# A change to a kernel

A Trainium2 kernel in raw Bass for eight cores. Each change is traced through the code before it is run; then its result is given, and at the end why.

## The inputs

From the reference program:

~~~python
D_MODEL = 2048
BATCH = 4
SEQ = 2048
DEPTH = 1
N_META = 16
S5_WIDTH = 1024
S5_GROUP = 16
S5_GROUPS = S5_WIDTH // S5_GROUP
S5_STATE = 64
N_DIR = 2
CONV_WIDTH = 1024
CONV_K = 3
FFN_HIDDEN = ((math.ceil(8 * D_MODEL / 3) + 255) // 256) * 256
IN_COLS = S5_WIDTH + 3 * CONV_WIDTH + 2 * D_MODEL
RMS_EPS = 1e-6
DT_MIN = 1e-3
DT_MAX = 1e-1
LAM_RE_MAX = -1e-4
kernel_name = 'hybrid_s5_shortconv_gated_encoder_block'
def setup_inputs(seed: int = 0) -> dict:
    key = jax.random.key(seed)
    ks = jax.random.split(key, 32)
    f32 = jnp.float32
    G, P, Q = S5_GROUPS, S5_STATE, S5_GROUP
    def nrm(k, shape, scale):
        return jax.random.normal(k, shape, f32) * scale
    x = nrm(ks[0], (BATCH, SEQ, D_MODEL), 1.0)
    meta = nrm(ks[1], (N_META, D_MODEL), 1.0)
    g_mix_pre = 1.0 + nrm(ks[2], (DEPTH, D_MODEL), 0.02)
    g_mix_post = 1.0 + nrm(ks[3], (DEPTH, D_MODEL), 0.02)
    g_ffn_pre = 1.0 + nrm(ks[4], (DEPTH, D_MODEL), 0.02)
    g_ffn_post = 1.0 + nrm(ks[5], (DEPTH, D_MODEL), 0.02)
    w_in = nrm(ks[6], (DEPTH, D_MODEL, IN_COLS), D_MODEL ** -0.5)
    gate_b = nrm(ks[7], (DEPTH, 2 * D_MODEL), 0.01)
    n_idx = jnp.arange(P, dtype=f32)
    lam_re = -0.5 + nrm(ks[8], (DEPTH, N_DIR, G, P), 0.01)
    lam_im = math.pi * n_idx + nrm(ks[9], (DEPTH, N_DIR, G, P), 0.01)
    log_dt = jax.random.uniform(ks[10], (DEPTH, N_DIR, G), f32,
                                math.log(DT_MIN), math.log(DT_MAX))
    b_re = nrm(ks[11], (DEPTH, N_DIR, G, P, Q), (2.0 * Q) ** -0.5)
    b_im = nrm(ks[12], (DEPTH, N_DIR, G, P, Q), (2.0 * Q) ** -0.5)
    c_re = nrm(ks[13], (DEPTH, N_DIR, G, Q, P), (2.0 * P) ** -0.5)
    c_im = nrm(ks[14], (DEPTH, N_DIR, G, Q, P), (2.0 * P) ** -0.5)
    d_skip = nrm(ks[15], (DEPTH, S5_WIDTH), 1.0)
    w_glu = nrm(ks[16], (DEPTH, S5_WIDTH, S5_WIDTH), S5_WIDTH ** -0.5)
    b_glu = nrm(ks[17], (DEPTH, S5_WIDTH), 0.01)
    w_s_up = nrm(ks[18], (DEPTH, S5_WIDTH, D_MODEL), S5_WIDTH ** -0.5)
    conv_w = nrm(ks[19], (DEPTH, CONV_K, CONV_WIDTH), CONV_K ** -0.5)
    conv_b = nrm(ks[20], (DEPTH, CONV_WIDTH), 0.01)
    w_c_up = nrm(ks[21], (DEPTH, CONV_WIDTH, D_MODEL), CONV_WIDTH ** -0.5)
    w_o = nrm(ks[22], (DEPTH, D_MODEL, D_MODEL), D_MODEL ** -0.5)
    w_ffn_in = nrm(ks[23], (DEPTH, D_MODEL, 2 * FFN_HIDDEN), D_MODEL ** -0.5)
    w_ffn_out = nrm(ks[24], (DEPTH, FFN_HIDDEN, D_MODEL), FFN_HIDDEN ** -0.5)
    return {'x': x, 'meta': meta, 'g_mix_pre': g_mix_pre, 'g_mix_post': g_mix_post,
            'g_ffn_pre': g_ffn_pre, 'g_ffn_post': g_ffn_post, 'w_in': w_in, 'gate_b': gate_b,
            'lam_re': lam_re, 'lam_im': lam_im, 'log_dt': log_dt, 'b_re': b_re, 'b_im': b_im,
            'c_re': c_re, 'c_im': c_im, 'd_skip': d_skip, 'w_glu': w_glu, 'b_glu': b_glu,
            'w_s_up': w_s_up, 'conv_w': conv_w, 'conv_b': conv_b, 'w_c_up': w_c_up,
            'w_o': w_o, 'w_ffn_in': w_ffn_in, 'w_ffn_out': w_ffn_out}
~~~

## The kernel

This version passes the check below. Parts that the changes do not touch are left out, as marked.

~~~python
import math
from contextlib import ExitStack
import numpy as np
import ml_dtypes
import concourse.bass as bass
import concourse.mybir as mybir
from concourse.ap import AP
from concourse.bass_utils import run_bass_kernel_spmd
F32 = mybir.dt.float32
BF16 = mybir.dt.bfloat16
I32 = mybir.dt.int32
ALU = mybir.AluOpType
AF = mybir.ActivationFunctionType
D = 2048
NTOK = 1024
NROW = 2080
NCH = 260
FFN = 5632
NFC = FFN // 128
TWO_PI = 2.0 * math.pi
SIN_S = 1.0 - 1e-5
MAGIC = 1.5 * 2.0 ** 23
NCORES = 8
LO = 16512
HI = 229376
NPOS = (130, 258)
HELD = (0, 2, 4)
LATE = (6, 8, 12, 14)
EARLY = (1, 3, 5, 7, 9, 10, 11, 13, 15)
TABLE_SET = {AF.Sqrt: "sqrt", AF.Exp: "exp", AF.Gelu_apprx_tanh: "gelu", AF.Sin: "silu", AF.Tanh: "silu", AF.Silu: "silu"}
def mk(v, dims, off=0):
    return AP(v.tensor, v.offset + off, [list(v.ap[0])] + [list(d) for d in dims])
class Op:
    def __init__(self, idx, eng, fns, cost, deps, prio, dma, slot, table, lag):
        self.idx, self.eng, self.fns, self.cost, self.deps = idx, eng, fns, cost, deps
        self.prio, self.dma, self.slot, self.table, self.lag = prio, dma, slot, table, lag
        self.is_output = False
class Sched:
    ENG = ("pe", "act", "dve", "pool", "sp")
    DMA_RATE = 330e3
    PIECE = 8
    BASE = {"A": 0, "S": 100000, "M": 300000}
    BASE_D = {"pe": 200000, "act": 50000, "dve": 50000, "pool": 50000, "sp": 50000}
    def __init__(self, nc, stack):
        self.nc, self.stack = nc, stack
        self.eng = {"pe": nc.tensor, "act": nc.scalar, "dve": nc.vector, "pool": nc.gpsimd, "sp": nc.sync}
        self.ops = []
        self.last_w, self.readers, self.seen = {}, {}, set()
        self.inherit, self.touch, self.tiles = {}, {}, []
        self.stream = "A"
        self.sub = None
    def tile(self, name, shape, dtype, addr):
        nbytes = int(np.prod(shape[1:])) * (2 if dtype == BF16 else 4)
        lo, hi = addr, addr + nbytes
        assert LO + hi <= HI, ("SBUF overflow", name, hi)
        assert name not in self.touch, name
        self.inherit[name] = [n for (n, a, b) in self.tiles if a < hi and lo < b]
        self.touch[name] = set()
        self.tiles.append((name, lo, hi))
        return self.nc.alloc_sbuf_tensor_at(name, list(shape), dtype, offset=LO + addr)
    def add(self, eng, fns, cost, reads, writes, dma=None, slot=None, table=None, lag=0.0, early=0):
        idx = len(self.ops)
        deps = set()
        for k in list(reads) + list(writes):
            tn = k[0] if isinstance(k, tuple) else k
            if k not in self.seen:
                self.seen.add(k)
                for n in self.inherit.get(tn, ()):
                    deps |= self.touch[n]
            if tn in self.touch:
                self.touch[tn].add(idx)
        for k in reads:
            if k in self.last_w:
                deps.add(self.last_w[k])
            if isinstance(k, tuple) and k[0] == "ps":
                for r in self.readers.get(k, ()):
                    if self.ops[r].eng != eng:
                        deps.add(r)
        for k in writes:
            rd = self.readers.get(k, ())
            deps.update(rd)
            if k in self.last_w and not rd:
                deps.add(self.last_w[k])
        for k in reads:
            self.readers.setdefault(k, []).append(idx)
        for k in writes:
            self.last_w[k] = idx
            self.readers[k] = []
        base = self.BASE_D[eng] if self.stream == "D" else self.BASE[self.stream]
        if eng == "pe" and self.stream == "S":
            base = -50000
        prio = ((base + self.sub if self.sub is not None else base) - early, idx)
        self.ops.append(Op(idx, eng, fns, cost, deps, prio, dma, slot, table, lag))
        return self.ops[-1]
# ... lines 95 to 147 left out
    def emit(self):
        seq = self.order()
        sem = {e: self.stack.enter_context(self.nc.semaphore("s_" + e)) for e in self.ENG}
# ... lines 151 to 154 left out
        def wait(e, src, val):
            if src == e and e == "pe":
                return
            if src not in cnt:
                val = dcnt[src]
            if known[e].get(src, 0) >= val:
                return
            known[e][src] = val
            self.eng[e].wait_ge(sem[src] if src in cnt else dsem[src], val)
        for i in seq:
# ... lines 165 to 172 left out
            if o.dma is not None:
                if o.slot not in dsem:
                    dsem[o.slot] = self.stack.enter_context(self.nc.semaphore("d_" + o.slot))
                    dcnt[o.slot] = 0
                dcnt[o.slot] += 16
                o.fns[0](self.eng[o.eng]).then_inc(dsem[o.slot], 16)
                where[i] = (o.slot, dcnt[o.slot])
            else:
                for f in o.fns:
# ... lines 182 to 185 left out
        for o in self.ops:
            if o.is_output:
                wait("sp", o.slot, 16)
        self.n_sems = len(dsem) + len(cnt)
    def dma(self, q, out, in_, nbytes, slot, reads=(), writes=(), is_output=False, lag=0.0):
        o = self.add(q, [lambda e: e.dma_start(out=out, in_=in_)], 1.0 if q == "pool" else 0.4, reads, writes, dma=nbytes, slot=slot, lag=lag)
        o.is_output = is_output
    def mms(self, items, reads, writes, lag=0.0):
        def one(o, l, r, st, sp):
            return lambda e: e.matmul(o, lhsT=l, rhs=r, start=st, stop=sp)
        n = self.PIECE if self.stream == "D" else len(items)
        for i in range(0, len(items), n):
            part = items[i:i + n]
            self.add("pe", [one(*it[:5]) for it in part], sum(max(0.025, it[5] / 2400.0 + 0.0025) for it in part), reads, writes, lag=lag)
    def transposes(self, items, reads, writes, early=100000):
        def one(o, i, idn):
            return lambda e: e.transpose(out=o, in_=i, identity=idn)
        self.add("pe", [one(*it) for it in items], 0.08 * len(items), reads, writes, early=early)
    def act(self, out, in_, func, n, reads, writes, bias=0.0, scale=1.0, accum=None):
        ap = (not isinstance(bias, float)) + (not isinstance(scale, float))
        cost = 0.19 + 0.09 * ap + n / 1200.0 + (0.19 if accum is not None else 0.0)
        kw = {} if accum is None else {"accum_out": accum}
        if func == AF.Copy and isinstance(scale, float) and scale == 1.0:
            fn = lambda e: e.copy(out=out, in_=in_)
        elif isinstance(bias, float) and bias == 0.0:
            fn = lambda e: e.activation(out=out, in_=in_, func=func, scale=scale, **kw)
        else:
            fn = lambda e: e.activation(out=out, in_=in_, func=func, bias=bias, scale=scale, **kw)
        self.add("act", [fn], cost, reads, writes, table=TABLE_SET.get(func))
    def tt(self, out, a, b, op, n, reads, writes, f=1.0):
        self.add("dve", [lambda e: e.tensor_tensor(out=out, in0=a, in1=b, op=op)], (n * f + 151) / 960.0, reads, writes)
    def stt(self, out, in0, scalar, in1, op0, op1, n, reads, writes):
        self.add("dve", [lambda e: e.scalar_tensor_tensor(out=out, in0=in0, scalar=scalar, in1=in1, op0=op0, op1=op1)],
                 (n + 151) / 960.0, reads, writes)
    def ts(self, out, in0, s1, s2, op0, op1, n, reads, writes, f=0.5):
        if s2 is None:
            fn = lambda e: e.tensor_scalar(out=out, in0=in0, scalar1=s1, scalar2=None, op0=op0)
        else:
            fn = lambda e: e.tensor_scalar(out=out, in0=in0, scalar1=s1, scalar2=s2, op0=op0, op1=op1)
        self.add("dve", [fn], (n * f + 151) / 960.0, reads, writes)
    def scan(self, out, d0, d1, n, reads, writes):
        self.add("dve", [lambda e: e.tensor_tensor_scan(out=out, data0=d0, data1=d1, initial=0.0, op0=ALU.mult, op1=ALU.add)],
                 (2 * n + 151) / 960.0, reads, writes)
    def copy(self, out, in_, n, reads, writes, f=1.0):
        self.add("dve", [lambda e: e.tensor_copy(out=out, in_=in_)], (n * f + 151) / 960.0, reads, writes)
    def memset(self, out, val, reads, writes):
        self.add("dve", [lambda e: e.memset(out, val)], 0.07, reads, writes)
    def fill(self, out, val, reads, writes):
        self.add("pool", [lambda e: e.memset(out, val)], 0.15, reads, writes)
    def recip(self, out, in_, reads, writes):
        self.add("dve", [lambda e: e.reciprocal(out=out, in_=in_)], 0.17, reads, writes)
    def rsum(self, out, in_, reads, writes):
        self.add("dve", [lambda e: e.tensor_reduce(out=out, in_=in_, axis=mybir.AxisListType.X, op=ALU.add)], 0.17, reads, writes)
def build_nc():
    nc = bass.Bass("TRN2", target_bir_lowering=False)
    with ExitStack() as stack:
        S = Sched(nc, stack)
        _program(nc, S)
        S.emit()
    print("model", round(S.model_end, 1), "us,", S.n_sems, "semaphores")
    return nc
def _program(nc, S):
    def din(name, shape, dt=F32):
        return nc.dram_tensor(name, list(shape), dt, kind="ExternalInput").ap()
    def scratch(name, shape, dt):
        return nc.dram_tensor(name, list(shape), dt, kind="Internal").ap()
    xseq = din("xseq", [NROW, D])
# ... lines 253 to 258 left out
    gains_d = din("gains", [4, 128, D])
# ... lines 260 to 266 left out
    out_d = nc.dram_tensor("out", [NTOK, D], F32, kind="ExternalOutput").ap()
# ... lines 268 to 270 left out
    gs_d = scratch("gs_d", [16, 128, NTOK], F32)
    hs_d = scratch("hs_d", [NTOK, D], F32)
    ps = [nc.alloc_psum_tensor("ps%d" % i, [128, 512], F32) for i in range(8)]
    pools = {"s": [0, 1, 2, 3], "a": [4, 5], "t": [6, 7], "d": [4, 5, 6, 7], "all": list(range(8))}
    rr = {"s": 0, "a": 0, "t": 0, "d": 0, "all": 0}
    def bank(p):
        i = pools[p][rr[p] % len(pools[p])]
        rr[p] += 1
        return ps[i], ("ps", i)
    def flat(ap):
        n = len(ap.ap) - 1
        names = "abcdef"[:n]
        return ap.rearrange("p " + " ".join(names) + " -> p (" + " ".join(names) + ")")
    cb = S.tile("cb", [128, 464], BF16, 0)
    kpos = S.tile("kpos", [128, 260], F32, 928)
    vecs = S.tile("vecs", [128, 136], F32, 1984)
    hb = S.tile("hb", [128, 40], F32, 2528)
    small = S.tile("small", [128, 64], F32, 2688)
# ... lines 289 to 292 left out
    V_GB, V_BGLU, V_CW, V_CB, V_DSK = 0, 32, 40, 64, 72
    hT = S.tile("hT", [128, 16, 1026], BF16, 3072)
    XIN = [S.tile("xin%d" % i, [128, D], F32, a) for i, a in enumerate((35904, 44096, 52288, 197248))]
    xslot = lambda i: i if i < 4 else (i - 4) % 3
    gpre = S.tile("gpre", [128, D], F32, 60480)
    XS = [S.tile("xs%d" % i, [128, D], BF16, 68672 + 4096 * i) for i in range(2)]
    slot_of = lambda i: (0, 1, 4, 5)[i % 4] if i < 9 else i % 2 if i < 14 else i % 4
    wus = S.tile("wus", [128, 8, 16, 128], BF16, 76864)
    XSE = [S.tile("xs%d" % (4 + i), [128, D], BF16, 109632 + 4096 * i) for i in range(2)]
    XS = dict(enumerate(XS + [None, None] + XSE))
    hTf = S.tile("hTf", [128, 16, 512], BF16, 109632)
    ubuf = S.tile("ubuf", [128, 8, 8, 130], BF16, 126016)
    uedge = S.tile("uedge", [128, 8, 32], BF16, 142656)
    hTe = S.tile("hTe", [128, 16, 32], BF16, 143168)
    tiles = [("own", t) for t in range(6)] + [("edge", 0)] + [("own", t) for t in range(6, 8)] + [("far", t) for t in range(8)]
    def load_x(i):
        kind, t = tiles[i]
        xb, key = XIN[xslot(i)], ("xin%d" % xslot(i),)
        slot = "xin%d" % xslot(i)
        if kind == "edge":
            S.dma("sp", xb[0:16, :], xseq[0:16, :], 131072, slot, writes=[key + (0,)])
            S.dma("sp", xb[16:32, :], xseq[NROW - 16:NROW, :], 131072, slot, writes=[key + (1,)])
        else:
            r0 = 16 + 128 * t + (1024 if kind == "far" else 0)
            for h in range(2 if i == 3 else 1):
                c = slice(1024 * h, 1024 * h + 1024) if i == 3 else slice(0, D)
                S.dma("sp", xb[:, c], xseq[r0:r0 + 128, c], 524288 if i == 3 else 1048576, slot + "h" * h, writes=[key + (h,)] if i == 3 else [key + (0,), key + (1,)])
    g96 = S.tile("g96", [128, 128], F32, 208320)
    gpt = S.tile("gpt", [128, 128], BF16, 208832)
    expo = S.tile("expo", [128, 18 * 64], F32, 159808)
    lam = S.tile("lam_s", [128, 192], F32, 207552)
# ... lines 324 to 330 left out
    GP = [("gpt", q) for q in range(3)]
# ... lines 332 to 343 left out
    GPRE = [("gpre", w) for w in range(4)]
# ... lines 345 to 349 left out
    def norm(i):
        kind, t = tiles[i]
        P = 32 if kind == "edge" else 128
        xb, xk = XIN[xslot(i)], [("xin%d" % xslot(i), 0), ("xin%d" % xslot(i), 1)]
        xs, sk = XS[slot_of(i)], [("xs%d" % slot_of(i), h) for h in range(2)]
        sc, ck = small[0:P, i:i + 1], ("small", i)
        if i == 3:
            halves = [(h, slice(1024 * h, 1024 * h + 1024)) for h in range(2)]
            for h, c in halves:
                S.act(xs[:, c], xb[:, c], AF.Square, 1024, [xk[h]], [sk[h], ("small", 32 + h)], accum=small[:, 32 + h:33 + h])
            S.tt(sc, small[:, 32:33], small[:, 33:34], ALU.add, 1, [("small", 32), ("small", 33)], [ck])
        else:
            S.act(xs[0:P, :], xb[0:P, :], AF.Square, D, xk + ([("small", 3)] if i == 4 else []), sk + [ck], accum=sc)
        S.act(sc, sc, AF.Sqrt, 1, [ck], [ck], bias=1e-6, scale=1.0 / D)
        S.recip(sc, sc, [ck], [ck])
        if i == 3:
            for h, c in halves:
                S.stt(xs[:, c], xb[:, c], sc, gpre[:, c], ALU.mult, ALU.mult, 1024, [xk[h], ck] + GPRE[2 * h:2 * h + 2], [sk[h]])
        else:
            S.stt(xs[0:P, :], xb[0:P, :], sc, gpre[0:P, :], ALU.mult, ALU.mult, D, xk + [ck] + GPRE, sk)
    def trans(i):
        kind, t = tiles[i]
        xs, sk = XS[slot_of(i)], [("xs%d" % slot_of(i), h) for h in range(2)]
        if kind == "edge":
            pb, pk = bank("t")
            pv = pb[:, 0:256].bitcast(BF16)
            S.transposes([(pv[:, k * 32:(k + 1) * 32], xs[0:32, k * 128:(k + 1) * 128], identb[0:32, 0:32]) for k in range(16)],
                         sk + ["cb"], [pk])
            S.copy(hTe[:], pv.rearrange("p (a b) -> p a b", a=16), 512, [pk], ["hTe"])
            S.copy(hT[:, :, 1024:1025], hTe[:, :, 15:16], 16, ["hTe"], [("hT", 8)])
            return
        for h in range(2):
            pb, pk = bank("t")
            pv = pb[:].bitcast(BF16)
            S.transposes([(pv[:, k * 128:(k + 1) * 128], xs[:, (8 * h + k) * 128:(8 * h + k + 1) * 128], identb) for k in range(8)],
                         [sk[h], "cb"], [pk])
            src = pv.rearrange("p (a b) -> p a b", a=8)
            if kind == "own":
                dst, dk = hT[:, 8 * h:8 * h + 8, 128 * t:128 * t + 128], ("hT", t)
            else:
                dst, dk = hTf[:, 8 * h:8 * h + 8, 128 * (t % 4):128 * (t % 4) + 128], ("hTf", t % 4)
            if h == 0:
                S.act(dst, src, AF.Copy, 1024, [pk], [dk + (h,)])
            else:
                S.copy(dst, src, 1024, [pk], [dk + (h,)], f=0.5)
        if kind == "far" and t == 0:
            S.copy(hT[:, :, 1025:1026], hTf[:, :, 0:1], 16, [("hTf", 0, 0), ("hTf", 0, 1)], [("hT", 9)])
    def uproj(src, keys, j0, nj, far):
        off = 0 if far else 2
        for m in range(8):
            pb, pk = bank("a")
            w = 128 * nj
            S.mms([(pb[:, 0:w], wus[:, m, k, :], src[:, k, :], k == 0, k == 15, w) for k in range(16)],
                  [("wus", m)] + keys, [pk])
            S.act(ubuf[:, m, j0:j0 + nj, off:off + 128], pb[:, 0:w].rearrange("p (j n) -> p j n", j=nj), AF.Copy, w,
                  [pk], [("ubuf", m, j0 // 2 + q) for q in range(nj // 2)])
            if j0 + nj == 8:
                uout(m, far)
    def uout(m, far):
        S.dma("act", u_d[far, m], flat(ubuf[:, m, :, :]), 266240, "uo%d%d" % (far, m), reads=[("ubuf", m, q) for q in range(5)],
              writes=[("u_d", m, far)])
    def uedge_copy(far):
        src = mk(uedge[:], [[32, 8], [1, 8], [8, 2]], off=16 * far)
        dst = mk(ubuf[:], [[1040, 8], [130, 8], [1, 2]], off=128 * far)
        S.copy(dst, src, 128, ["uedge"], [("ubuf", m, 4) for m in range(8)])
    def stage_a(i):
        if i + 1 < len(tiles):
            norm(i + 1)
        if i + 4 < len(tiles):
            load_x(i + 4)
        trans(i)
        if i in (3, 5, 8):
            j0, nj = {3: (0, 4), 5: (4, 2), 8: (6, 2)}[i]
            uproj(hT[:, :, 128 * j0:128 * (j0 + nj)], [("hT", t, h) for t in range(j0, j0 + nj) for h in range(2)], j0, nj, 0)
        if i == 6:
            pb, pk = bank("a")
# ... lines 426 to 440 left out
    S.stream = "S"
    for (dst, src, n, name) in ((lam, lam_d, 98304, "lam_s"), (vecs, vecs_d, 69632, "vecs"), (kpos, cf_d, 133120, "kpos")):
        S.dma("sp", dst[:], src, n, name, reads=[("small", 5)], writes=[name])
    tbK = S.tile("tbK", [128, 2, 18 * 64], F32, 146496)
    wtab = S.tile("wtab", [128, 2, 8 * 64], F32, 155712)
    sm = S.tile("sm", [128, 12, 64], F32, 208320)
    TT = [S.tile("tt%d" % i, [128, 18 * 64], F32, 172672 + 4608 * i) for i in range(6)]
    qi = S.tile("qi", [128, 18 * 64], I32, 172672 + 4608 * 6)
# ... lines 449 to 452 left out
    LRE, LIM, LDT = lam[:, 0:64], lam[:, 64:128], lam[:, 128:192]
    (s_lr, s_dt, s_ldt, s_th, s_zr, s_zi, s_den, s_t1, s_t2, s_t3, s_rho, s_phi) = range(12)
    def sv(i):
        return sm[:, i, :]
    def sk(i):
        return ("sm", i)
    NT = 18 * 64
    def range_reduce(r, x, q, n, keys):
        rk, xk, qk = keys
        S.ts(q, x, 1.0 / TWO_PI, None, ALU.mult, None, n, [xk], [qk])
        S.stt(r, q, -TWO_PI, x, ALU.mult, ALU.add, n, [qk, xk], [rk])
# ... lines 464 to 470 left out
    K_ = ["tt%d" % i for i in range(6)]
# ... lines 472 to 475 left out
    S.act(SS, T1, AF.Sin, NT, [K_[4]], [K_[2]], scale=SIN_S)
    S.act(T2, T1, AF.Abs, NT, [K_[4]], [K_[5]])
    S.act(CC, T2, AF.Sin, NT, [K_[5], ("small", 63)], [K_[3]], bias=halfpi, scale=-SIN_S)
    ARE, AIM = tbK[:, 0, :], tbK[:, 1, :]
# ... lines 480 to 500 left out
    WR, WI = wtab[:, 0, :], wtab[:, 1, :]
# ... lines 502 to 507 left out
    ASUM, WSUM = ARE[:, 512:1024], AIM[:, 512:1024]
# ... lines 509 to 515 left out
    S.stream = "A"
    for i in range(2, 4):
        XS[i] = S.tile("xs%d" % i, [128, D], BF16, 189056 + 4096 * i)
    for i in range(7, len(tiles)):
        stage_a(i)
    S.stream = "S"
    PT = S.tile("ptmp", [128, 2, 1024], F32, 159808)
    Wt = S.tile("Wt", [128, 2, 8, 128], BF16, 168000)
    M1 = [S.tile("M1_%d" % i, [128, 2, 8, 128], BF16, 172672 + 4096 * i) for i in range(2)]
    Mst = [S.tile("Mst%d" % i, [128, 2, 2, 4, 128], BF16, 180864 + 4096 * i) for i in range(2)]
    Vst = [S.tile("Vst%d" % i, [128, 2, 2, 4, 128], BF16, 189056 + 4096 * i) for i in range(2)]
    tA = S.tile("trA", [128, 1032], F32, 197248)
    tB = S.tile("trB", [128, 1032], F32, 201376)
    bsum = S.tile("bsum", [128, 2, 128], F32, 211392)
    PB = [S.tile("pB0", [128, 4, 128], F32, 205504), S.tile("pB1", [128, 4, 128], F32, 144192)]
    def prep1(b):
        p = b % 2
        pB, pk = PB[p], "pB%d" % p
# ... lines 534 to 542 left out
        BR, BI, CR, CI = range(4)
# ... lines 544 to 548 left out
        cs = lambda i: mk(bsum[:, i, :], [[16, 8], [0, 8], [1, 16]])
# ... lines 550 to 559 left out
    def prep2(b):
        p = b % 2
        WK = [("Wt", 0), ("Wt", 1)]
        MK = [("M1_%d" % p, 0), ("M1_%d" % p, 1)]
# ... lines 564 to 591 left out
    UB = [S.tile("Ub%d" % i, [128, 8, NCH], BF16, 57408 + 4160 * i) for i in range(2)]
    Xt = S.tile("Xt", [128, 2064], F32, 82112)
    Pt = S.tile("Pt", [128, 2064], F32, 82112 + 8256)
    Qt = S.tile("Qt", [128, 2064], F32, 82112 + 16512)
    CO = [S.tile("CO0", [128, 520], F32, 106880), S.tile("CO1", [128, 1032], F32, 108960)]
    SN = [S.tile("SN0", [128, 1040], F32, 113088), S.tile("SN1", [128, 2064], F32, 117248)]
    RH = [S.tile("RH0", [128, 520], F32, 125504), S.tile("RH1", [128, 1032], F32, 127584)]
    Gt = S.tile("Gt", [128, 2, 2, 4, 128], BF16, 131712)
    yt = S.tile("yt", [128, 8, 128], F32, 135808)
    GO = [S.tile("go%d" % i, [128, 8, 128], BF16, 139904 + 2048 * i) for i in range(2)]
    def load_u(b):
        ub = UB[b % 2]
        for far in range(2):
            for j in range(8):
                src = u_d[far, b].rearrange("(g c) (j n) -> j c g n", g=8, j=8)[j]
                S.dma("sp", ub[16 * j:16 * j + 16, :, 130 * far:130 * far + 130], src, 33280, "ub%d%d" % (far, b % 2), reads=[("u_d", b, far)],
                      writes=[("Ub%d" % (b % 2), j, far)])
    def ukeys(b):
        return [("Ub%d" % (b % 2), j, far) for j in range(8) for far in range(2)]
    def trig(b, d):
        NP = NPOS[d]
        W = 4 * NP
# ... lines 614 to 616 left out
        TK = [("trA", gq) for gq in range(4)]
# ... lines 618 to 626 left out
    def scan_stage(b, d):
        p = b % 2
        NP = NPOS[d]
        W = 4 * NP
# ... lines 631 to 643 left out
        XK = [("Xt", ri, gq) for ri in range(2) for gq in range(4)]
        PK = [("Pt", 0), ("Pt", 1)]
        SK = [("SN%d" % d, 0), ("SN%d" % d, 1)]
# ... lines 647 to 655 left out
        cs = mk(CO[d][:], [[0, 2], [NP, 4], [1, 128]], off=k0)
# ... lines 657 to 692 left out
    S.sub = 0
    prep1(0)
    prep2(0)
    S.sub = 9
# ... lines 697 to 700 left out
        S.sub = 10 * (b + 1)
# ... lines 702 to 712 left out
    S.sub = None
    S.stream = "D"
    WR_ = [S.tile("wr%d" % i, [128, 16, 128], BF16, 35904 + 4096 * i) for i in range(3)]
    xcs = S.tile("xcs", [128, 1280], F32, 48192)
    vv = S.tile("vv", [128, NTOK], F32, 53312)
    cv = S.tile("cv", [128, 8, NTOK], BF16, 65728)
    ring = [0]
    def wload(src, k=16):
        i = ring[0] % 3
        ring[0] += 1
        S.dma("pool", flat(WR_[i][:, 0:k, :]), src, k * 65536, "wr%d" % i, writes=[("wr%d" % i,)])
        return WR_[i], ("wr%d" % i,)
    HT = [("hT", t, h) for t in range(8) for h in range(2)]
    HALO = [("hT", 8), ("hT", 9)]
    S3 = [(0, 342), (342, 684), (684, 1026)]
    def xmap(lo, hi):
        if hi <= 1024:
            return [(lo, hi)]
        return [(lo, 1024), (1024, 1026)]
    for j in range(8):
# ... lines 733 to 746 left out
        ZK = [("xcs", lo, a) for (lo, hi) in S3 for (a, z) in xmap(lo, hi)]
# ... lines 748 to 756 left out
        for blk in range(2):
# ... lines 758 to 761 left out
    CV = [[("cv", j, blk) for j in range(8)] for blk in range(2)]
    TC = [S.tile("tc%d" % i, [128, 512], F32, 48192 + 2048 * i) for i in range(2)]
    YS = [S.tile("ys%d" % i, [128, 512], F32, 52352 + 2048 * i) for i in range(2)]
    KEEP = list(zip(TC + YS, ("tc0", "tc1", "ys0", "ys1")))
# ... lines 766 to 768 left out
        for blk in range(2):
# ... lines 770 to 778 left out
    for e, m in enumerate(EARLY):
        wg, wgk = wload(w_in[32 + m])
        for blk in range(2):
            cs = slice(512 * blk, 512 * blk + 512)
            pg, pgk = bank("d")
            S.mms([(pg[:], wg[:, k, :], hT[:, k, cs], k == 0, k == 15, 512) for k in range(16)], [wgk] + HT, [pgk])
            kt, kk = KEEP[(2 * e + blk) % 4]
            S.act(kt[:], pg[:], AF.Tanh, 512, [pgk, "hb"], [kk], bias=hb[:, m:m + 1], scale=0.5)
            S.dma("sp", gs_d[m][:, cs], kt[:], 262144, kk, reads=[kk], writes=[("gs_d", m, blk)], lag=2.0)
    HOLD = [S.tile("hold%d" % i, [128, 512], F32, 65728 + 2048 * i if i < 4 else 207040 + 2048 * (i - 4)) for i in range(6)]
    for h, m in enumerate(HELD):
        wg, wgk = wload(w_in[32 + m])
        for blk in range(2):
            cs = slice(512 * blk, 512 * blk + 512)
            pg, pgk = bank("d")
            S.mms([(pg[:], wg[:, k, :], hT[:, k, cs], k == 0, k == 15, 512) for k in range(16)], [wgk] + HT, [pgk])
            S.act(HOLD[2 * h + blk][:], pg[:], AF.Tanh, 512, [pgk, "hb"], ["hold%d" % (2 * h + blk)], bias=hb[:, m:m + 1], scale=0.5)
    S.stream = "M"
    wgl = S.tile("wgl", [128, 8, 1024], BF16, 144000)
    for kq in range(4):
        S.dma("pool", flat(wgl[:, 2 * kq:2 * kq + 2, :]), w_glu[:, 2048 * kq:2048 * kq + 2048], 1048576, "wgl%d" % kq,
              reads=[("gs_d", EARLY[kq + 2], 0)], writes=[("wgl", kq)])
    gT = S.tile("gT", [128, 8, 8, 128], BF16, 160384)
    for b in range(8):
        for g8 in range(8):
            src = g_d[b].rearrange("(i c) (g n) -> g c i n", i=8, g=8)[g8]
            q = "sp" if b < 7 else ("sp", "act", "pool")[g8 % 3]
            S.dma(q, gT[16 * g8:16 * g8 + 16, b, :, :], src, 32768, "gT%d%s" % (b, q), reads=[("g_d", b)], writes=[("gT", b, g8)])
    GK = [("gT", b, g8) for b in range(8) for g8 in range(8)]
    g3 = S.tile("g3", [128, 8, NTOK], BF16, 180416)
    YR = [S.tile("yr%d" % i, [128, 512], F32, 196800 + 2048 * i) for i in range(5)]
    WS = [S.tile("ws%d" % i, [128, 8, 128], BF16, 35904 + 2048 * i) for i in range(5)]
    WG = [S.tile("wg%d" % i, [128, 16, 128], BF16, 46144 + 4096 * i) for i in range(2)]
    TS = [S.tile("tsm%d" % i, [128, 512], F32, 54336 + 2048 * i) for i in range(4)]
    mgd = S.tile("mgd", [128, 16, NTOK], BF16, 82112)
    GS = [S.tile("gs%d" % i, [128, NTOK], F32, 164032 + 4096 * i) for i in range(2)]
    gT2 = gT[:].rearrange("p b i n -> p b (i n)")
    WK = [("wgl", kq) for kq in range(4)]
    def glu(m, blk, pb, pk, ks):
        S.mms([(pb[:], wgl[:, k, 128 * m:128 * m + 128], gT2[:, k, 512 * blk:512 * blk + 512], k == 0, k == 7, 512) for k in ks],
              WK + [("gT", k, g8) for k in ks for g8 in range(8)], [pk])
    first = {}
    for q, i in enumerate((4, 5, 6, 7, 0, 1, 2, 3)):
        first[q] = (ps[i], ("ps", i))
        glu(q // 2, q % 2, *first[q], range(6))
    for m in range(8):
        for blk in range(2):
# ... lines 826 to 832 left out
            S.act(TS[ti][:], pb[:], AF.Tanh, 512, [pk, "hb"], ["tsm%d" % ti], bias=hb[:, 32 + m:33 + m], scale=0.5)
            S.stt(g3[:, m, 512 * blk:512 * blk + 512], TS[ti][:], 1.0, gT2[:, m, 512 * blk:512 * blk + 512], ALU.add, ALU.mult, 512,
                  ["tsm%d" % ti] + GK, [("g3", m, blk)])
    G3 = [("g3", m, blk) for m in range(8) for blk in range(2)]
    for m in range(16):
        wi, gi = m % 5, LATE.index(m) % 2 if m in LATE else 0
        late = [("gT", 7, g8) for g8 in range(8)]
        S.dma("pool", flat(WS[wi][:]), w_s_up[m], 524288, "ws%d" % wi, reads=late if 2 <= m < 5 else [], writes=["ws%d" % wi])
        if m in EARLY:
            ei = EARLY.index(m) % 2
            gs, gk = GS[ei], ("gs%d" % ei,)
            S.dma("sp", gs[:], gs_d[m], 524288, "gs%d" % ei, reads=[("gs_d", m, 0), ("gs_d", m, 1)], writes=[gk])
        elif m in LATE:
            S.dma("pool", flat(WG[gi][:]), w_in[32 + m], 1048576, "wg%d" % gi, reads=late if m in LATE[:2] else [], writes=["wg%d" % gi])
        for blk in range(2):
            yi = (2 * m + blk) % 5
            S.dma("sp", YR[yi][:], yc_d[m][:, 512 * blk:512 * blk + 512], 262144, "yr%d" % yi, reads=[("yc_d", m, blk)], writes=["yr%d" % yi])
        for blk in range(2):
            cs = slice(512 * blk, 512 * blk + 512)
            ti = (2 * m + blk) % 4
            t, tk = TS[ti], "tsm%d" % ti
            if m in EARLY:
                src, sk_ = gs[:, cs], gk
            elif m in HELD:
                hi = 2 * HELD.index(m) + blk
                src, sk_ = HOLD[hi][:], "hold%d" % hi
            else:
                pg, pgk = bank("all")
                S.mms([(pg[:], WG[gi][:, k, :], hT[:, k, cs], k == 0, k == 15, 512) for k in range(16)], ["wg%d" % gi] + HT, [pgk])
                S.act(t[:], pg[:], AF.Tanh, 512, [pgk, "hb"], [tk], bias=hb[:, m:m + 1], scale=0.5)
                src, sk_ = t[:], tk
            pc, pck = bank("all")
            S.mms([(pc[:], WS[wi][:, k, :], g3[:, k, cs], k == 0, k == 7, 512) for k in range(8)], ["ws%d" % wi] + G3, [pck])
            S.stt(t[:], src, 1.0, pc[:], ALU.add, ALU.mult, 512, [sk_, pck], [tk])
            yi = (2 * m + blk) % 5
            S.stt(mgd[:, m, cs], t[:], 0.5, YR[yi][:], ALU.mult, ALU.add, 512, [tk, "yr%d" % yi], [("mgd", m, blk)])
    at_wo = lambda q: (73920, 78016, 65728, 69824)[q] if q < 4 else 114880 + 4096 * (q - 4)
    WO = [S.tile("wo%d" % q, [128, 4, 512], BF16, at_wo(q)) for q in range(16)]
    for nb in range(4):
        for kq in range(4):
            q = 4 * nb + kq
            after = ([("gs_d", EARLY[-3 + min(kq, 1)], 1)], [("g3", kq, 0)], [("mgd", 12 + kq, 0)], [("mgd", 15, 1)])[nb]
            S.dma("pool", flat(WO[q][:]), w_o[nb][:, 2048 * kq:2048 * kq + 2048], 1048576, "wo%d" % q, reads=after, writes=["wo%d" % q])
    gpost = S.tile("gpost", [128, D], F32, 164032)
    gfpre = S.tile("gfpre", [128, D], F32, 172224)
    S.dma("sp", gpost[:], gains_d[1], 1048576, "gpost", writes=["gpost"])
    S.dma("sp", gfpre[:], gains_d[2], 1048576, "gfpre", reads=[("mgd", 15, 0)], writes=["gfpre"])
    OS = [S.tile("os%d" % i, [128, D], F32, a) for i, a in enumerate((180416, 188608, 56384, 35904, 44096))]
    xr = S.tile("xr", [128, D], F32, 196800)
    XG = [S.tile("xg%d" % i, [128, D], BF16, a) for i, a in enumerate((204992, 52288))]
    hN = S.tile("hN", [128, 16, NTOK], BF16, 3072)
    ssq = S.tile("ssq", [128, 48], F32, 209088)
    sg = S.tile("sg", [128, 32], F32, 209280)
    sqo = S.tile("sqo", [128, 512], BF16, 209408)
    def rnorm(dst, dk, src, srck, bias):
        S.act(dst, src, AF.Sqrt, 1, srck, [dk], bias=bias, scale=1.0 / D)
        S.recip(dst, dst, [dk], [dk])
    def project(t, nb):
        os_, ok = OS[t % 5], "os%d" % (t % 5)
        pb, pk = bank("all")
        S.mms([(pb[:], mgd[:, k, 128 * t:128 * t + 128], WO[4 * nb + k // 4][:, k % 4, :], k == 0, k == 15, 512) for k in range(16)],
              ["wo%d" % (4 * nb + kq) for kq in range(4)] + [("mgd", m, t // 4) for m in range(16)], [pk])
        S.act(sqo[:], pb[:], AF.Square, 512, [pk], ["sqo", ("ssq", t, nb)], accum=ssq[:, 4 * t + nb:4 * t + nb + 1])
        S.tt(os_[:, 512 * nb:512 * nb + 512], pb[:], gpost[:, 512 * nb:512 * nb + 512], ALU.mult, 512, [pk, "gpost"], [(ok, nb)])
    def load_r(t):
        for h in range(2):
            hc = slice(1024 * h, 1024 * h + 1024)
            S.dma("sp", xr[:, hc], xseq[16 + 128 * t:144 + 128 * t, hc], 524288, "xr%d" % h, writes=[("xr", h)])
    load_r(0)
    def finish(t):
        os_, ok = OS[t % 5], "os%d" % (t % 5)
        xg, xk = XG[(t + 1) % 2], "xg%d" % ((t + 1) % 2)
        OK = [(ok, nb) for nb in range(4)]
        r1, r1k = sg[:, 2 * t:2 * t + 1], ("sg", 2 * t)
        r2, r2k = sg[:, 2 * t + 1:2 * t + 2], ("sg", 2 * t + 1)
        S.rsum(r1, ssq[:, 4 * t:4 * t + 4], [("ssq", t, nb) for nb in range(4)], [r1k])
        rnorm(r1, r1k, r1, [r1k], 4e-6)
        for h in range(2):
            hc = slice(1024 * h, 1024 * h + 1024)
            S.stt(os_[:, hc], os_[:, hc], r1, xr[:, hc], ALU.mult, ALU.add, 1024, OK[2 * h:2 * h + 2] + [r1k, ("xr", h)], OK[2 * h:2 * h + 2])
        if t + 1 < 8:
            load_r(t + 1)
        S.dma("sp", hs_d[128 * t:128 * t + 128, :], os_[:], 1048576, ok, reads=OK, writes=[("hs_d", t)])
        S.act(xg[:], os_[:], AF.Square, D, OK, [xk, r2k], accum=r2)
        rnorm(r2, r2k, r2, [r2k], 1e-6)
        S.stt(xg[:], os_[:], r2, gfpre[:], ALU.mult, ALU.mult, D, OK + [r2k, "gfpre"], [xk])
        for h in range(2):
            pb, pk = bank("all")
            pv = pb[:].bitcast(BF16)
            S.transposes([(pv[:, k * 128:(k + 1) * 128], xg[:, (8 * h + k) * 128:(8 * h + k + 1) * 128], identb) for k in range(8)],
                         [xk, "cb"], [pk], early=0)
            src = pv.rearrange("p (a b) -> p a b", a=8)
            dst = hN[:, 8 * h:8 * h + 8, 128 * t:128 * t + 128]
            if h == 0:
                S.act(dst, src, AF.Copy, 1024, [pk], [("hN", t, h)])
            else:
                S.copy(dst, src, 1024, [pk], [("hN", t, h)], f=0.5)
    for nb in range(4):
        for t in range(5):
            project(t, nb)
    for t in range(8):
        if t >= 3 and t + 2 < 8:
            for nb in range(4):
                project(t + 2, nb)
        finish(t)
    WF = [S.tile("wf%d" % i, [128, 16, 128], BF16, 35904 + 4096 * i) for i in range(5)]
    SG = [S.tile("sgt%d" % i, [128, 512], F32, 56384 + 2048 * i) for i in range(4)]
    agr = S.tile("agr", [128, NFC, NTOK], BF16, 64576)
    fr = [0]
    def fload(src):
        i = fr[0] % 5
        fr[0] += 1
        S.dma("pool", flat(WF[i][:]), src, 1048576, "wf%d" % i, writes=[("wf%d" % i,)])
        return WF[i], ("wf%d" % i,)
    HN = [[("hN", t, h) for t in range(4 * blk, 4 * blk + 4) for h in range(2)] for blk in range(2)]
    for mi in range(NFC):
        wg, wgk = fload(w_fi[mi])
        wu, wuk = fload(w_fi[NFC + mi])
        for blk in range(2):
            cs = slice(512 * blk, 512 * blk + 512)
            pg, pgk = bank("all")
            S.mms([(pg[:], wg[:, k, :], hN[:, k, cs], k == 0, k == 15, 512) for k in range(16)], [wgk] + HN[blk], [pgk])
            pu, puk = bank("all")
            S.mms([(pu[:], wu[:, k, :], hN[:, k, cs], k == 0, k == 15, 512) for k in range(16)], [wuk] + HN[blk], [puk])
            ti = (2 * mi + blk) % 4
            S.act(SG[ti][:], pg[:], AF.Silu, 512, [pgk], ["sgt%d" % ti])
            S.tt(agr[:, mi, cs], pu[:], SG[ti][:], ALU.mult, 512, [puk, "sgt%d" % ti], [("agr", mi, blk)])
    WFO = [S.tile("wfo%d" % i, [128, 11, 512], BF16, 154688 + 11264 * i) for i in range(4)]
    gp2a = S.tile("gp2a", [128, 1536], F32, 199744)
    gp2b = S.tile("gp2b", [128, 512], F32, 205888)
    S.dma("sp", gp2a[:], gains_d[3][:, 0:1536], 786432, "gp2a", writes=["gp2a"])
    S.dma("sp", gp2b[:], gains_d[3][:, 1536:2048], 262144, "gp2b", writes=["gp2b"])
    facc = S.tile("facc", [128, 8, 1536], F32, 3072)
    HSA = [S.tile("hsa0", [128, 1536], F32, 52224), None]
    HSB = [S.tile("hsb0", [128, 512], F32, 58368), S.tile("hsb1", [128, 512], F32, 209280)]
    STG = [S.tile("stg%d" % i, [128, 512], F32, 60416 + 2048 * i) for i in range(2)]
    fs = S.tile("fs", [128, 48], F32, 208000)
    sqj = S.tile("sqj", [128, 512], BF16, 208256)
    def evac(t, nb, pb, pk):
        S.act(sqj[:], pb[:], AF.Square, 512, [pk], ["sqj", ("fs", t, nb)], accum=fs[:, 4 * t + nb:4 * t + nb + 1])
        if nb < 3:
            S.tt(facc[:, t, 512 * nb:512 * nb + 512], pb[:], gp2a[:, 512 * nb:512 * nb + 512], ALU.mult, 512, [pk, "gp2a"], [("facc", t, nb)])
        else:
            S.tt(STG[t % 2][:], pb[:], gp2b[:], ALU.mult, 512, [pk, "gp2b"], ["stg%d" % (t % 2)])
    def fomm(t, kc, pb, pk):
        S.mms([(pb[:], agr[:, 11 * kc + k, 128 * t:128 * t + 128], WFO[kc][:, k, :], kc == 0 and k == 0, kc == 3 and k == 10, 512)
               for k in range(11)], [("wfo%d" % kc,)] + [("agr", 11 * kc + k, t // 4) for k in range(11)], [pk])
    for nb in range(4):
# ... lines 981 to 991 left out
    HSA[1] = S.tile("hsa1", [128, 1536], F32, 199744)
    def load_h(t):
        i = t % 2
        S.dma("sp", HSA[i][:], hs_d[128 * t:128 * t + 128, 0:1536], 786432, "hsa%d" % i, reads=[("hs_d", t)], writes=["hsa%d" % i])
        S.dma("sp", HSB[i][:], hs_d[128 * t:128 * t + 128, 1536:2048], 262144, "hsb%d" % i, reads=[("hs_d", t)], writes=["hsb%d" % i])
    load_h(0)
    load_h(1)
    for t in range(8):
        i = t % 2
        pb, pk = ps[t], ("ps", t)
# ... lines 1002 to 1008 left out
        for c in range(3 if t == 7 else 1):
            lo, hi = (512 * c, 512 * c + 512) if t == 7 else (0, 1536)
            FK = [("facc", t, nb) for nb in range(lo // 512, hi // 512)]
# ... lines 1012 to 1018 left out
def _consts():
    r = np.arange(128)
    ii, jj = r[:, None] // 16, r[None, :] // 16
    cb = np.zeros((128, 464), np.float32)
    cb[:, 0:128] = np.eye(128)
    for p in (0, 64, 96):
        cb[p:p + 16, 128:144] = np.eye(16)
    cb[:, 144:208] = np.concatenate([np.eye(64), np.eye(64)], 0)
    cb[:, 208:336] = (jj >= ii)
    cb[:, 336:464] = (ii >= jj)
    cf = np.arange(NCH, dtype=np.float32)
    return np.ascontiguousarray(np.broadcast_to(cf[None, :], (128, NCH))), cb.astype(ml_dtypes.bfloat16)
def _blocks(w, n):
    k, c = w.shape[0] // 128, w.shape[1] // n
    return np.ascontiguousarray(np.asarray(w).reshape(k, 128, c, n).transpose(2, 1, 0, 3)).reshape(c, 128, k * n)
def _core_inputs(inp, b, half, shared):
# ... lines 1035 to 1039 left out
        xseq = np.concatenate([meta, perm(x[:1024]), perm(x[1024:]), z16], 0)
        od = (0, 1)
    else:
        xseq = np.concatenate([z16, perm(x[1024:][::-1]), perm(x[:1024][::-1]), meta[::-1]], 0)
# ... lines 1044 to 1046 left out
    src = [np.asarray(inp[k])[0] for k in ("lam_re", "lam_im", "log_dt", "b_re", "b_im", "c_re", "c_im")]
# ... lines 1048 to 1059 left out
    def fm(v):
        return np.asarray(v, np.float32).reshape(-1, 128).T
# ... lines 1062 to 1070 left out
    vecs[:, 72:136] = np.tile(np.asarray(inp["d_skip"][0]).reshape(64, 16).T, (8, 1))
# ... lines 1072 to 1074 left out
_NC_CACHE = {}
# ... lines 1076 to 1104 left out
~~~

## The check

Each version is built for the chip and then run in the instruction-level simulator with its race detector on. The run must end, and the outputs must be finite and agree with the reference within bounds. A version can fail by a data race, a semaphore race, a deadlock, NaN or inf, wrong values, a read of memory that it has not written, or a refusal by the build. The simulator fills memory that was never written with NaN and refuses most reads of bytes that still belong to an earlier tile. The race detector takes semaphore waits and drains, with what follows from them, as order. Queue order serves between TensorE's matmuls and transposes, except in the row-tile case below; on another engine it does not order a compute instruction's write after an earlier compute instruction's read, whatever the distance. It also counts as data races, when nothing orders them, two engines on one PSUM bank and 32-partition quadrant, reads included; two matmuls from different row tiles of one tiling mode into one bank and quadrant; and two Pool instructions in which different Q7 cores both read or both write the same 16 partitions, the cores being counted from each operand's start partition. A wait on an engine's compute instruction covers its earlier compute instructions. Most reads of SBUF or PSUM bytes last written under another tensor's name are refused, padding included.

## Change 1, to the kernel above

~~~diff
--- before.py
+++ after.py
@@ -24,6 +24,7 @@
 LO = 16512
 HI = 229376
 NPOS = (130, 258)
+FLIPPED = 3
 HELD = (0, 2, 4)
 LATE = (6, 8, 12, 14)
 EARLY = (1, 3, 5, 7, 9, 10, 11, 13, 15)
@@ -49,14 +50,20 @@
         self.inherit, self.touch, self.tiles = {}, {}, []
         self.stream = "A"
         self.sub = None
-    def tile(self, name, shape, dtype, addr):
+    def region(self, name, lo, hi):
+        self.inherit[name] = [n for (n, a, b) in self.tiles if a < hi and lo < b]
+        self.touch[name] = set()
+        self.tiles.append((name, lo, hi))
+    def tile(self, name, shape, dtype, addr, parts=None):
         nbytes = int(np.prod(shape[1:])) * (2 if dtype == BF16 else 4)
         lo, hi = addr, addr + nbytes
         assert LO + hi <= HI, ("SBUF overflow", name, hi)
         assert name not in self.touch, name
-        self.inherit[name] = [n for (n, a, b) in self.tiles if a < hi and lo < b]
-        self.touch[name] = set()
-        self.tiles.append((name, lo, hi))
+        if parts is None:
+            self.region(name, lo, hi)
+        else:
+            for i in range(parts[1]):
+                self.region("%s%d" % (parts[0], i), lo + i * nbytes // parts[1], lo + (i + 1) * nbytes // parts[1])
         return self.nc.alloc_sbuf_tensor_at(name, list(shape), dtype, offset=LO + addr)
     def add(self, eng, fns, cost, reads, writes, dma=None, slot=None, table=None, lag=0.0, early=0):
         idx = len(self.ops)
@@ -190,6 +197,8 @@
     def dma(self, q, out, in_, nbytes, slot, reads=(), writes=(), is_output=False, lag=0.0):
         o = self.add(q, [lambda e: e.dma_start(out=out, in_=in_)], 1.0 if q == "pool" else 0.4, reads, writes, dma=nbytes, slot=slot, lag=lag)
         o.is_output = is_output
+    def flip(self, out, in_, nbytes, slot, reads, writes):
+        self.add("sp", [lambda e: e.dma_start(out=out, in_=in_, transpose=True)], 0.4, reads, writes, dma=1.5 * nbytes, slot=slot)
     def mms(self, items, reads, writes, lag=0.0):
         def one(o, l, r, st, sp):
             return lambda e: e.matmul(o, lhsT=l, rhs=r, start=st, stop=sp)
@@ -378,16 +387,15 @@
             S.copy(hTe[:], pv.rearrange("p (a b) -> p a b", a=16), 512, [pk], ["hTe"])
             S.copy(hT[:, :, 1024:1025], hTe[:, :, 15:16], 16, ["hTe"], [("hT", 8)])
             return
-        for h in range(2):
+        if kind == "far":
+            S.flip(hTf[:, :, 128 * (t % 4):128 * (t % 4) + 128], xs[:], 524288, "xs%d" % slot_of(i), sk, [("hTf", t % 4, 0), ("hTf", t % 4, 1)])
+        for h in range(2 if kind == "own" else 0):
             pb, pk = bank("t")
             pv = pb[:].bitcast(BF16)
             S.transposes([(pv[:, k * 128:(k + 1) * 128], xs[:, (8 * h + k) * 128:(8 * h + k + 1) * 128], identb) for k in range(8)],
                          [sk[h], "cb"], [pk])
             src = pv.rearrange("p (a b) -> p a b", a=8)
-            if kind == "own":
-                dst, dk = hT[:, 8 * h:8 * h + 8, 128 * t:128 * t + 128], ("hT", t)
-            else:
-                dst, dk = hTf[:, 8 * h:8 * h + 8, 128 * (t % 4):128 * (t % 4) + 128], ("hTf", t % 4)
+            dst, dk = hT[:, 8 * h:8 * h + 8, 128 * t:128 * t + 128], ("hT", t)
             if h == 0:
                 S.act(dst, src, AF.Copy, 1024, [pk], [dk + (h,)])
             else:
@@ -810,7 +818,7 @@
     WS = [S.tile("ws%d" % i, [128, 8, 128], BF16, 35904 + 2048 * i) for i in range(5)]
     WG = [S.tile("wg%d" % i, [128, 16, 128], BF16, 46144 + 4096 * i) for i in range(2)]
     TS = [S.tile("tsm%d" % i, [128, 512], F32, 54336 + 2048 * i) for i in range(4)]
-    mgd = S.tile("mgd", [128, 16, NTOK], BF16, 82112)
+    mgd = S.tile("mgd", [128, 8, 16, 128], BF16, 82112, parts=("mg", 8))
     GS = [S.tile("gs%d" % i, [128, NTOK], F32, 164032 + 4096 * i) for i in range(2)]
     gT2 = gT[:].rearrange("p b i n -> p b (i n)")
     WK = [("wgl", kq) for kq in range(4)]
@@ -865,21 +873,23 @@
             S.mms([(pc[:], WS[wi][:, k, :], g3[:, k, cs], k == 0, k == 7, 512) for k in range(8)], ["ws%d" % wi] + G3, [pck])
             S.stt(t[:], src, 1.0, pc[:], ALU.add, ALU.mult, 512, [sk_, pck], [tk])
             yi = (2 * m + blk) % 5
-            S.stt(mgd[:, m, cs], t[:], 0.5, YR[yi][:], ALU.mult, ALU.add, 512, [tk, "yr%d" % yi], [("mgd", m, blk)])
+            four = lambda v: v.rearrange("p (a n) -> p a n", a=4)
+            S.stt(mgd[:, 4 * blk:4 * blk + 4, m, :], four(t[:]), 0.5, four(YR[yi][:]), ALU.mult, ALU.add, 512, [tk, "yr%d" % yi],
+                  [("mg%d" % (4 * blk + i), m) for i in range(4)])
     at_wo = lambda q: (73920, 78016, 65728, 69824)[q] if q < 4 else 114880 + 4096 * (q - 4)
     WO = [S.tile("wo%d" % q, [128, 4, 512], BF16, at_wo(q)) for q in range(16)]
     for nb in range(4):
         for kq in range(4):
             q = 4 * nb + kq
-            after = ([("gs_d", EARLY[-3 + min(kq, 1)], 1)], [("g3", kq, 0)], [("mgd", 12 + kq, 0)], [("mgd", 15, 1)])[nb]
+            after = ([("gs_d", EARLY[-3 + min(kq, 1)], 1)], [("g3", kq, 0)], [("mg0", 12 + kq)], [("mg4", 15)])[nb]
             S.dma("pool", flat(WO[q][:]), w_o[nb][:, 2048 * kq:2048 * kq + 2048], 1048576, "wo%d" % q, reads=after, writes=["wo%d" % q])
     gpost = S.tile("gpost", [128, D], F32, 164032)
     gfpre = S.tile("gfpre", [128, D], F32, 172224)
     S.dma("sp", gpost[:], gains_d[1], 1048576, "gpost", writes=["gpost"])
-    S.dma("sp", gfpre[:], gains_d[2], 1048576, "gfpre", reads=[("mgd", 15, 0)], writes=["gfpre"])
+    S.dma("sp", gfpre[:], gains_d[2], 1048576, "gfpre", reads=[("mg0", 15)], writes=["gfpre"])
     OS = [S.tile("os%d" % i, [128, D], F32, a) for i, a in enumerate((180416, 188608, 56384, 35904, 44096))]
-    xr = S.tile("xr", [128, D], F32, 196800)
-    XG = [S.tile("xg%d" % i, [128, D], BF16, a) for i, a in enumerate((204992, 52288))]
+    XR = [S.tile("xr%d" % i, [128, D], F32, a) for i, a in enumerate((196800, 82112))]
+    XG = [S.tile("xg%d" % i, [128, D], BF16, a) for i, a in enumerate((204992, 52288, 98496))]
     hN = S.tile("hN", [128, 16, NTOK], BF16, 3072)
     ssq = S.tile("ssq", [128, 48], F32, 209088)
     sg = S.tile("sg", [128, 32], F32, 209280)
@@ -888,20 +898,24 @@
         S.act(dst, src, AF.Sqrt, 1, srck, [dk], bias=bias, scale=1.0 / D)
         S.recip(dst, dst, [dk], [dk])
     def project(t, nb):
-        os_, ok = OS[t % 5], "os%d" % (t % 5)
+        oi = 3 if t == 7 else t % 5
+        os_, ok = OS[oi], "os%d" % oi
         pb, pk = bank("all")
-        S.mms([(pb[:], mgd[:, k, 128 * t:128 * t + 128], WO[4 * nb + k // 4][:, k % 4, :], k == 0, k == 15, 512) for k in range(16)],
-              ["wo%d" % (4 * nb + kq) for kq in range(4)] + [("mgd", m, t // 4) for m in range(16)], [pk])
+        S.mms([(pb[:], mgd[:, t, k, :], WO[4 * nb + k // 4][:, k % 4, :], k == 0, k == 15, 512) for k in range(16)],
+              ["wo%d" % (4 * nb + kq) for kq in range(4)] + [("mg%d" % t, m) for m in range(16)], [pk])
         S.act(sqo[:], pb[:], AF.Square, 512, [pk], ["sqo", ("ssq", t, nb)], accum=ssq[:, 4 * t + nb:4 * t + nb + 1])
         S.tt(os_[:, 512 * nb:512 * nb + 512], pb[:], gpost[:, 512 * nb:512 * nb + 512], ALU.mult, 512, [pk, "gpost"], [(ok, nb)])
     def load_r(t):
         for h in range(2):
             hc = slice(1024 * h, 1024 * h + 1024)
-            S.dma("sp", xr[:, hc], xseq[16 + 128 * t:144 + 128 * t, hc], 524288, "xr%d" % h, writes=[("xr", h)])
+            S.dma("sp", XR[t % 2][:, hc], xseq[16 + 128 * t:144 + 128 * t, hc], 524288, "xr%d%d" % (t % 2, h), writes=[("xr%d" % (t % 2), h)])
     load_r(0)
+    load_r(1)
     def finish(t):
-        os_, ok = OS[t % 5], "os%d" % (t % 5)
-        xg, xk = XG[(t + 1) % 2], "xg%d" % ((t + 1) % 2)
+        oi = 3 if t == 7 else t % 5
+        os_, ok = OS[oi], "os%d" % oi
+        xi = (1, 0, 1, 0, 2, 1, 0, 2)[t]
+        xg, xk = XG[xi], "xg%d" % xi
         OK = [(ok, nb) for nb in range(4)]
         r1, r1k = sg[:, 2 * t:2 * t + 1], ("sg", 2 * t)
         r2, r2k = sg[:, 2 * t + 1:2 * t + 2], ("sg", 2 * t + 1)
@@ -909,13 +923,16 @@
         rnorm(r1, r1k, r1, [r1k], 4e-6)
         for h in range(2):
             hc = slice(1024 * h, 1024 * h + 1024)
-            S.stt(os_[:, hc], os_[:, hc], r1, xr[:, hc], ALU.mult, ALU.add, 1024, OK[2 * h:2 * h + 2] + [r1k, ("xr", h)], OK[2 * h:2 * h + 2])
-        if t + 1 < 8:
-            load_r(t + 1)
+            S.stt(os_[:, hc], os_[:, hc], r1, XR[t % 2][:, hc], ALU.mult, ALU.add, 1024, OK[2 * h:2 * h + 2] + [r1k, ("xr%d" % (t % 2), h)], OK[2 * h:2 * h + 2])
+        if t + 2 < 8:
+            load_r(t + 2)
         S.dma("sp", hs_d[128 * t:128 * t + 128, :], os_[:], 1048576, ok, reads=OK, writes=[("hs_d", t)])
         S.act(xg[:], os_[:], AF.Square, D, OK, [xk, r2k], accum=r2)
         rnorm(r2, r2k, r2, [r2k], 1e-6)
         S.stt(xg[:], os_[:], r2, gfpre[:], ALU.mult, ALU.mult, D, OK + [r2k, "gfpre"], [xk])
+        if t < FLIPPED:
+            S.flip(hN[:, :, 128 * t:128 * t + 128], xg[:], 524288, xk, [xk], [("hN", t, 0), ("hN", t, 1)])
+            return
         for h in range(2):
             pb, pk = bank("all")
             pv = pb[:].bitcast(BF16)
@@ -935,14 +952,15 @@
             for nb in range(4):
                 project(t + 2, nb)
         finish(t)
-    WF = [S.tile("wf%d" % i, [128, 16, 128], BF16, 35904 + 4096 * i) for i in range(5)]
+    WF = [S.tile("wf%d" % i, [128, 16, 128], BF16, a) for i, a in enumerate((52288, 35904, 40000, 44096, 48192, 90304, 94400, 164032, 168128))]
     SG = [S.tile("sgt%d" % i, [128, 512], F32, 56384 + 2048 * i) for i in range(4)]
     agr = S.tile("agr", [128, NFC, NTOK], BF16, 64576)
     fr = [0]
     def fload(src):
-        i = fr[0] % 5
+        n = fr[0]
+        i = (5, 6, 3, 4, 7, 8)[n] if n < 6 else (n - 6) % 5
         fr[0] += 1
-        S.dma("pool", flat(WF[i][:]), src, 1048576, "wf%d" % i, writes=[("wf%d" % i,)])
+        S.dma("pool", flat(WF[i][:]), src, 1048576, "wf%d" % i, reads=[("hN", 2, 0)] if n < 6 else [], writes=[("wf%d" % i,)])
         return WF[i], ("wf%d" % i,)
     HN = [[("hN", t, h) for t in range(4 * blk, 4 * blk + 4) for h in range(2)] for blk in range(2)]
     for mi in range(NFC):
~~~

### Trace

**Step 1. The diff, in order.**
- `FLIPPED = 3` is a new constant.
- `region` is split out of `tile`. `parts=(prefix, n)` registers n equal sub-regions instead of one name.
- `flip` is an sp `dma_start` with `transpose=True`, on a named slot.
- `trans`: far tiles go xs to hTf by `flip` on slot `xs%d`, with no "t" banks. Own tiles are unchanged.
- `mgd` becomes `[128, 8, 16, 128]` at 82112, with parts `mg0..mg7`.
- The merge `stt` writes four token tiles through 3-D views. The keys in `after` and `gfpre` are renamed.
- `xr` becomes `XR[0]` at 196800 and `XR[1]` at 82112. `XG[2]` is new at 98496.
- `project` uses a new lhsT view, and tile 7 uses os3.
- `load_r` alternates buffers. `load_r(0)` and `load_r(1)` are issued up front, then `load_r(t + 2)`.
- `finish`: new xg rotation, and `flip` for t < 3.
- `WF` has nine buffers. The first six loads use indices 5, 6, 3, 4, 7, 8 and read `("hN", 2, 0)`.

**Step 2. Regions.** The `mgd` bytes are 8·16·128·2 = 32768, so each part is 4096. mg0 is 82112..86208, mg1 86208..90304, mg2 90304..94400, mg3 94400..98496 and mg4 98496..102592. A key `("mg0", m)` has `k[0] == "mg0"`, which is in `touch`, so inheritance and touches both work. Nothing later names `"mgd"` as a key in the printed lines.

**Step 3. Far transposes.** `xs` is [128, 2048] bf16, and the output is `hTf[:, :, 128*(t%4):...]`, [128, 16, 128]. The Trainium skill's DMA page asks for HWDGE, a 2-byte dtype, partitions a multiple of 16, an SBUF destination and 32-byte alignment. The issuer is sp and the dtype is BF16. 16512 + 109632 divides by 32, and column steps are 256 bytes. Whether the builder accepts a 3-D output with a 2-D input is not shown in the printed lines. The intended result, out[p, k, n] = xs[n, 128k + p], equals the old PE one.

Could two transpose streams overlap? Every flip is issued from sp, so there is one stream.

Is slot `xs1` shared by two flips in flight? Tiles 9, 11 and 13 use xs1. The `norm` of the later tile writes xs1 keys whose reader is the earlier flip, so it waits for that completion, and the next flip follows that norm. Those waits keep the counts in sequence.

hTf overlaps xs4 and xs5 (109632..117824). These were used for i < 9, and the first flip at i = 9 inherits their touches. The halo copy reads `("hTf", 0, 0)` and `("hTf", 0, 1)`, both written by the flip.

**Step 4. Merge write.** For m = 0, blk = 0 the output is `mgd[:, 0:4, 0, :]`, shape [128, 4, 128], and `four(t)` matches it. For m = 15, blk = 1 it is tiles 4..7. Keys mg0..mg3 belong to blk 0 and mg4..mg7 to blk 1. `project(t, nb)` reads `mgd[:, t, k, :]`, [128, 128], with sixteen `("mg%d" % t, m)` keys. Index and keys agree. `four(YR)` is a plain split of SBUF data, legal for VectorE.

**Step 5. XR[1].** `XR[1]` is F32 [128, 2048], so its bytes are 82112..90304, exactly mg0 plus mg1. Who still needs those bytes when `load_r(1)` may run?

`add` collects inherited order once, at the first sight of a key: `deps |= self.touch[n]`. That set holds only the operations added so far. The program order is `def load_r`, `load_r(0)`, `load_r(1)`, `def finish`, and only then `for nb in range(4): for t in range(5): project(t, nb)`.

At `load_r(1)`, `("xr1", 0)` and `("xr1", 1)` are new. `touch["mg0"]` and `touch["mg1"]` contain the merge `stt` writes and the few loads that name `("mg0", 12 + kq)` or `("mg0", 15)`. No `project` has been added. The DMA therefore waits for the last blk 0 merge and for older tiles such as Xt, but for no matmul of project(0, ·) or project(1, ·).

**Step 6. Does the other side close it?** `project(0, 0)` reads `("mg0", m)`. Its dependencies are `last_w` of those keys, which are the merges, plus the WO loads and the bank. `("mg0", m)` was already seen, so no inheritance is repeated, and mg0's inherit list was fixed before xr1 existed. No key links it to xr1. The sp wait before the DMA and the PE wait before the matmul both name the same merge on dve and nothing of each other.

Could PE progress be implied on sp by some other wait? The DMA's dependencies are all older than the projects. `order` and part of `emit` are left out, but dependencies are what they receive, and no printed line adds one. A wait already met for the sp queue cannot cover a project, since none is required before this load. The load also cannot be held back by `finish`, which is added later and needs this data only at finish(1).

**Step 7. Extent.** There are 20 groups of 16 matmuls at about 0.216 us, roughly 69 us in all. Tiles 0 and 1 are read in every nb, the last time near the end. The two 512 KiB loads become ready at the last blk 0 merge, the same moment at which project(0, 0) lacks only its banks and weights. Load and matmuls touch the same bytes with no order. If the load lands first, project reads fp32 residual bytes under the name mgd; if it lands during the sweep, later nb groups do. In either case the pair is unordered.

**Step 8. The other overlaps.** `XG[2]` is 98496..102592, exactly mg4. It is first seen in finish(4), after all four project(4, nb) calls were added, so it inherits them. `load_r(3)` in finish(1) follows the first XR[1] reader through `("xr1", h)`. os3 for tile 7 is written by projects added at t = 5, after finish(3), and its keys carry that wait.

xg order is 1, 0, 1, 0, 2, 1, 0, 2. The tile 2 square on xg1 waits for the tile 0 flip, its reader, so slot `xg1` counts in sequence.

**Step 9. WF.** wf5 is mg2 (90304) and wf6 is mg3 (94400). They are first seen after every project was added, so the reads are inherited. wf7 and wf8 at 164032 and 168128 lie in gpost, whose last reader was also already added. agr reaches 90304 at offset 25728, around mi = 12, and each `("agr", mi, blk)` key inherits afresh, after the mi = 0 matmuls on wf5 and wf6. The first six loads use distinct buffers, and n = 6 starts the ring at index 0.

**Step 10. Weighing.** The one fault found is `load_r(1)` being added before the projects that read mg0 and mg1. The missing order holds on every schedule. It would show as a DMA write unordered with TensorE reads. The race is the likely report, because the pair is unordered on every schedule. A builder refusal of the 3-D transpose is an open but unsupported possibility. The forecast is a data race.

Verdict before the run: it fails with a data race (chance of passing: 4 in 100).

### Result

The version failed with a data race.

~~~text
RaceCondition: Single-core race (core 0)
WRITE(xr1_169) without proper synchronization with prior op READ(mgd_142) which is PE instruction #4769, but this WRITE is only synchronized with PE instructions through #4768. The current op is SDMA packets on HWDGE queue of SP (qSPDynamicHW) engines 0,1,2,3,4,5,6,7,8,9,10,11,12,13,14,15 (#330 on engine 0).
Prior Instruction I-8715 :  PE Matmult out=[dt.float32@ps0_set:[[512, 128], [1, 512]]] in=[dt.bfloat16@wo0_145_set:[[2048, 128], [1, 512]], dt.bfloat16@mgd_142_set:[[16384, 128], [1, 128]]] start_tensor_calc=True stop_tensor_calc=False tile_size=(128, 128) tile_position=(0, 0) 
Current Instruction I-8821 :  SP DMACopy out=[dt.float32@xr1_169_set:[[2048, 128], [1, 1024]]] in=[dt.float32@xseq_set+294912:[[2048, 128], [1, 1024]]] queue=qSPDynamicHW mode=Copy oob_is_err=True cce_op=AluOpType.bypass single_packet=False ant_dge_precooked=True  update:S[d_xr10]+=16
~~~

## Trying a fix

Step 5 found this: I-8821 writes xr1_169 from xseq offset 294912, row 144, so it is `load_r(1)` half 0. I-8715, PE #4769, starts `project(0, 0)` on mgd_142; synchronization stops at #4768. `load_r(1)` must be added after the projection loop to inherit those reads.

~~~diff
--- before.py
+++ after.py
@@ -911,5 +911,4 @@
             S.dma("sp", XR[t % 2][:, hc], xseq[16 + 128 * t:144 + 128 * t, hc], 524288, "xr%d%d" % (t % 2, h), writes=[("xr%d" % (t % 2), h)])
     load_r(0)
-    load_r(1)
     def finish(t):
         oi = 3 if t == 7 else t % 5
@@ -948,4 +947,5 @@
         for t in range(5):
             project(t, nb)
+    load_r(1)
     for t in range(8):
         if t >= 3 and t + 2 < 8:
~~~

At its new place `load_r(1)` first names both xr1 keys after all eight projections of tiles 0 and 1, so it inherits every read of mg0 and mg1, and it still precedes `finish(1)`. No byte or semaphore is added, and its dependencies are all older, so no cycle arises. XG[2] and the new WF buffers already inherit their readers. What remains is a hidden fault in the later transposes or the left-out lines, which seems unlikely. Chance of passing: 88 in 100.

The patched version passed the check.

The pass confirms that no second fault was hidden, as far as the check sees; the patched version was not run on a chip. The patch cures the fault: `load_r(1)` now waits for the projections of tiles 0 and 1. It gives up the overlap of that load with their matmuls, which read the same bytes. Both `XR` buffers, the flips and the nine `WF` buffers stay.

## Why change 1 failed

The rule that decides the case comes from the code of `add`: a region's users must be added before the first sight of the keys that cover its bytes in the tile that takes them over, because `deps |= self.touch[n]` runs only at a key's first sight.

Before the change the single `xr` lay at 196800, clear of `mgd`. Its first load took over bytes of `YR`, whose readers, the merges, had all been added by then, and later loads followed their readers through `("xr", h)`.

A chip could be harmed too. Nothing orders the DMA after the reads, and the Trainium skill's overview calls unsynchronised concurrent access to the same memory a real hazard; fp32 residual could be multiplied as bf16.

The trace in hindsight. The forecast was right, and step 5 decided it, with step 6 showing that no key links back.

Step 9 holds. Each mi takes 2048 bytes and 25728 / 2048 = 12.56, so mi = 12 is right, and each new `("agr", mi, blk)` key inherits at its first sight from every overlapping tile; by the first sight of the mi = 12 keys the mi = 0 matmuls on wf5 and wf6 are all added.

Step 3's doubt about the 3-D transpose being refused at build is settled: the program was built and simulated. Step 6 leaned on nothing unseen beyond `order` and part of `emit`.

Step 7 is wrong on when the loads become ready. `touch["mg0"]` also holds the four WO loads that read `("mg0", 12 + kq)` and the `gfpre` load that reads `("mg0", 15)`. `load_r(1)` therefore waits for those DMAs too, and `gfpre` itself starts only after the last blk 0 merge. None of them follows a projection, so the missing order stands.

To carry over. When dependencies are gathered from operations already added, check for each new tile laid over a live one that all of the old tile's reads and writes are added before the new tile's keys over those bytes are first named, above all for a prefetch hoisted ahead of the loop that reads the old bytes.
